# A change to a kernel

A Trainium2 kernel in Tile. Each change is traced through the code before it is run; then its result is given, and at the end why.

## The inputs

From the reference program:

~~~python
D_MODEL = 1024
BATCH = 1
SEQ = 512
DEPTH = 1
CHUNK = 64
Q_BLOCK = 128
EPS = 1e-6
DN_HEADS = 8
DN_DK = 128
DN_DV = 128
DN_CONV = 4
MLA_HEADS = 8
MLA_NOPE = 128
MLA_ROPE = 64
MLA_DV = 128
MLA_KV_RANK = 256
ROPE_THETA = 10000.0
D_FF = 2816
FFN_CONV = 3
DN_QK = DN_HEADS * DN_DK
DN_V = DN_HEADS * DN_DV
MLA_QD = MLA_HEADS * (MLA_NOPE + MLA_ROPE)
MLA_VD = MLA_HEADS * MLA_DV
IN_SPLITS = (DN_QK, DN_QK, DN_V, DN_V, DN_HEADS, DN_HEADS, MLA_QD, MLA_KV_RANK, MLA_ROPE, D_MODEL, D_MODEL)
D_IN = DN_QK * 2 + DN_V * 2 + DN_HEADS * 2 + MLA_QD + MLA_KV_RANK + MLA_ROPE + 2 * D_MODEL
PLE_DIM = 256
BRANCH_WIDTH = D_MODEL // 2
N_BRANCH = 4
SG_BLOCK = 128
SG_GROUPS = 4
SG_WIDTH = BRANCH_WIDTH
GLA_HEADS = 4
GLA_DK = 64
GLA_DV = BRANCH_WIDTH // GLA_HEADS
GLA_RANK = 16
GLA_TAU = 16.0
ATT_HEADS = 8
ATT_HD = BRANCH_WIDTH // ATT_HEADS
ATT_BAND = 9
MAX_REL = 256
REL_TABLE = CHUNK + MAX_REL
CONV_WIDTH = BRANCH_WIDTH
CONV_K = 31
D_FF_2 = 4 * D_MODEL
def setup_inputs(seed=0):
    out = dict(first_inputs(seed))
    for name, value in second_inputs(seed + 1).items():
        if name != "x":
            out[name + "_2"] = value
    return out
def setup_inputs(seed=0):
    import zlib
    import numpy as np
    out = dict(_drawn_inputs(seed))
    spreads = {}
    factors = {'norm1_w': 8.0,
     'dn_norm_w': 8.0,
     'mla_kv_norm_w': 8.0,
     'mla_w_uk': 3.143,
     'mla_q_norm_w': 8.0,
     'mla_k_norm_w': 8.0,
     'norm2_w': 7.398,
     'ffn_conv_b': 26.603,
     'sg_ln_g_2': 35.832,
     'sg_ln_b_2': 64.0,
     'gla_b_a_2': 16.563,
     'gla_norm_g_2': 31.984,
     'conv_dw_b_2': 70.896,
     'conv_ln_g_2': 200.0,
     'conv_ln_b_2': 200.0,
     'b_gate_2': 51.735,
     'norm3_g_2': 200.0,
     'b_ple_gate_2': 200.0,
     'norm1_g_2': 5.079,
     'sg_b_2': 25.296,
     'gla_w_a2_2': 4.927,
     'att_rel_bias_2': 31.533,
     'norm2_g_2': 8.0,
     'p_2': 8.0,
     'w_ple_gate_2': 8.0,
     'w_ple_2': 8.0}
    for name, (base, spread) in spreads.items():
        noise = np.random.default_rng([zlib.crc32(name.encode()), seed]).standard_normal(out[name].shape)
        drawn = base * np.exp(spread * noise) if base else spread * noise
        out[name] = __import__('jax').numpy.asarray(drawn.astype(out[name].dtype))
    for name, factor in factors.items():
        out[name] = (out[name] * factor).astype(out[name].dtype)
    return out
~~~

## The kernel

This version passes the check below. Parts that the changes do not touch are left out, as marked.

~~~python
from contextlib import ExitStack
import numpy as np
import concourse.bass as bass
import concourse.tile as tile
from concourse import mybir
F32 = mybir.dt.float32
F32R = mybir.dt.float32r
I32 = mybir.dt.int32
AF = mybir.ActivationFunctionType
ALU = mybir.AluOpType
AX = mybir.AxisListType
P = 128
T = 512
D = 1024
KD = 8
EPS = 1e-6
NEG = -1e30
VECS = [
    ("c", 8), ("b_ada", 48), ("norm1_w", 8), ("dn_conv", 96), ("dn_dt", 4), ("dn_alog", 4),
# ... lines 20 to 24 left out
VO = {}
# ... lines 26 to 30 left out
CONSTS = [
    ("ident", 128), ("ones", 128), ("cst", 4), ("inv", 1), ("sgn", 1),
# ... lines 33 to 37 left out
CO = {}
_o = 0
for _n, _c in CONSTS:
    CO[_n] = (_o, _c)
    _o += _c
NCST = _o
_o = 0
for _n, _c in DCONSTS:
    CO[_n] = (_o, _c)
# ... lines 47 to 52 stand in the diff
def constants():
    out = np.zeros((P, NCST), np.float32)
    outd = np.zeros((P, NDCST), np.float32)
    def put(name, a):
        o, n = CO[name]
        (outd if name in DNAMES else out)[:, o:o + n] = a
    j = np.arange(P)
    i64 = np.arange(64)
    half = j // 64
    put("ident", np.eye(P))
    put("ones", 1.0)
    put("bdones", half[:, None] == half[None, :])
    put("onesA", (half == 0)[:, None] * np.ones((1, P)))
    put("onesB", (half == 1)[:, None] * np.ones((1, P)))
# ... lines 67 to 76 left out
    put("eye16", np.eye(16).reshape(1, 256))
# ... lines 78 to 86 left out
def wtiles(w):
    k, n = w.shape
    return np.ascontiguousarray(w.reshape(k // P, P, n // P, P).transpose(2, 1, 0, 3))
def cols(v):
    return v.reshape(-1, P).T
def layout(i):
    a = {}
    a["xT"] = np.ascontiguousarray(i["x"][0].T.reshape(KD, P, T).transpose(1, 0, 2))
    a["pT"] = np.ascontiguousarray(i["p_2"][0, 0].T.reshape(2, P, T).transpose(1, 0, 2))
    a["pos"] = np.ascontiguousarray(i["positions"])
    a["consts"], a["dconsts"] = constants()
# ... lines 98 to 102 left out
    def halves(v):
        v = v.reshape(4, 2)
        return np.concatenate([np.broadcast_to(v[:, 0][None], (64, 4)), np.broadcast_to(v[:, 1][None], (64, 4))])
    parts = {
        "c": cols(i["c"][0]), "b_ada": cols(i["b_ada"][0]), "norm1_w": cols(i["norm1_w"][0]),
        "dn_conv": i["dn_conv_w"][0].reshape(4, 24, P).transpose(2, 1, 0).reshape(P, 96),
# ... lines 109 to 111 left out
        "qr": rope2(qn), "qrs": rope2s(qn), "kr": rope2(kn), "krs": rope2s(kn),
        "fcw": i["ffn_conv_w"][0].reshape(3, 22, P).transpose(2, 1, 0).reshape(P, 66),
        "fcb": cols(i["ffn_conv_b"][0]),
        "n1g": cols(i["norm1_g_2"][0]), "n2g": cols(i["norm2_g_2"][0]), "n3g": cols(i["norm3_g_2"][0]),
        "fg": cols(i["final_g_2"]), "bg": cols(i["b_gate_2"][0].reshape(-1)),
        "bple": cols(i["b_ple_gate_2"][0]),
        "cdw": i["conv_dw_w_2"][0].reshape(31, 4, P).transpose(2, 1, 0).reshape(P, 124),
        "cdb": cols(i["conv_dw_b_2"][0]), "clg": cols(i["conv_ln_g_2"][0]), "clb": cols(i["conv_ln_b_2"][0]),
        "gng": cols(i["gla_norm_g_2"][0]), "gba": cols(i["gla_b_a_2"][0]),
# ... lines 121 to 127 stand in the diff
    o = np.cumsum([0, 1024, 1024, 1024, 1024, 8, 8, 1536, 256, 64, 1024, 1024])
    q3 = w[:, o[6]:o[7]].reshape(D, 8, 192)
    a["w_dn"] = wtiles(w[:, :4096])
    a["w_misc"] = np.ascontiguousarray(
        np.concatenate([w[:, o[8]:o[9]], w[:, o[4]:o[6]]], axis=1).reshape(KD, P, 80).transpose(1, 0, 2))
    a["w_qn"] = wtiles(q3[:, :, :128].reshape(D, 1024))
    a["w_qr"] = wtiles(q3[:, :, 128:].reshape(D, 512))
    a["w_ckv"] = wtiles(w[:, o[7]:o[8]])
    a["w_gdn"] = wtiles(w[:, o[9]:o[10]])
    a["w_gml"] = wtiles(w[:, o[10]:o[11]])
    a["w_uk"] = wtiles(i["mla_w_uk"][0])
    a["w_uv"] = np.ascontiguousarray(i["mla_w_uv"][0].reshape(2, P, 4, 256).transpose(2, 1, 0, 3))
    for n in ("w_out_dn", "w_out_mla", "w_o"):
        a[n] = wtiles(i[n][0])
    a["ffn_up"] = wtiles(i["ffn_w_up"][0])
    a["ffn_down"] = wtiles(i["ffn_w_down"][0])
    w = i["w_in_2"][0]
    o = np.cumsum([0, 512, 512, 256, 256, 512, 512, 16, 512, 512, 512, 512, 512])
    def tok(m):
        return np.ascontiguousarray(m.reshape(KD, P, 2, 256).transpose(2, 1, 0, 3))
    for n, k in (("w_su", 0), ("w_gq", 2), ("w_gk", 3), ("w_gr", 5), ("w_aq", 7), ("w_ak", 8), ("w_ca", 10),
                 ("w_cg", 11)):
        a[n] = wtiles(w[:, o[k]:o[k + 1]])
    for n, k in (("w_sv", 1), ("w_gv", 4), ("w_av", 9)):
        a[n] = tok(w[:, o[k]:o[k + 1]])
    a["w_ga"] = np.ascontiguousarray(w[:, o[6]:o[7]].reshape(KD, P, 16).transpose(1, 0, 2))
    a["w_a2"] = np.ascontiguousarray(i["gla_w_a2_2"][0])
    a["sg_g"] = np.ascontiguousarray(i["sg_ln_g_2"])
    a["sg_bb"] = np.ascontiguousarray(i["sg_ln_b_2"])
    a["sg_w"] = np.ascontiguousarray(i["sg_w_2"][0].transpose(2, 0, 1))
    a["sg_b"] = np.ascontiguousarray(i["sg_b_2"][0].reshape(1, 512))
    r = i["att_rel_bias_2"][0]
    a["relp"] = np.ascontiguousarray(np.pad(r, ((0, 0), (64, 256)), mode="edge")[:, ::-1])
    a["w_br"] = np.stack([wtiles(i["w_branch_2"][0, n]) for n in range(4)])
    a["w_ga4"] = np.stack([wtiles(i["w_gate_2"][0, n]) for n in range(4)])
    a["w_out2"] = wtiles(i["w_out_2"][0])
    a["w_ff1"] = wtiles(i["w_ff1_2"][0])
    a["w_ff2"] = wtiles(i["w_ff2_2"][0])
    a["w_pg"] = wtiles(i["w_ple_gate_2"][0])
    a["w_ple"] = wtiles(i["w_ple_2"][0])
# ... lines 168 to 177 left out
def body(tc, A):
    with ExitStack() as ctx:
        _body(ctx, tc, A)
def _body(ctx, tc, A):
    nc = tc.nc
    PS = bass.MemoryType.PSUM
    def pool(name, bufs=1, space=None, side="left"):
        if space is None:
            return tc.tile_pool(name=name, bufs=bufs, side=side, reuse_waits="tile")
        return tc.tile_pool(name=name, bufs=bufs, space=space, reuse_waits="tile")
    const = ctx.enter_context(pool("const"))
    CS = const.tile([P, NCST], F32, name="CS")
    VS = const.tile([P, NV], F32, name="VS")
    mod = const.tile([P, 48], F32, name="mod")
    s1 = const.tile([P, KD], F32, name="s1")
    s2 = const.tile([P, KD], F32, name="s2")
    krraw = const.tile([64, T], F32, name="krraw")
    CH = 1024
    DC = [None]
    SP = [None]
    def C(name, i=0, n=None):
        o, m = CO[name]
        t = DC[0] if name in DNAMES else CS
        return t[:, o + i:o + (m if n is None else i + n)]
    def V(name, i=0, n=1):
        o, _ = VO[name]
        return VS[:, o + i:o + i + n]
    eps = C("cst", 0, 1)
    table = [None]
    before, group = [], []
    def after(i, others):
        for o in others:
            tc.add_manual_dep(i.ins, o.ins.name,
                              mybir.DependencyInfo(mybir.DependencyClass.NoSync, mybir.DependencyReason.DATA),
                              reason="table set order")
    def actf(func, **kw):
        if func not in (AF.Ln, AF.Exp):
            i = nc.scalar.activation(func=func, **kw)
            after(i, group)
            before.append(i)
            table[0] = None
            return i
        if table[0] is None:
            table[0] = tc.keep_in_program_order(nc.scalar.preload_act_table_set("natural_log_exp_and_others"))
            after(table[0], before)
            before.clear()
            group.clear()
        i = nc.scalar.activation(func=func, **kw)
        after(i, [table[0]])
        group.append(i)
        return i
    def acts(func, **kw):
        i = nc.scalar.activation(func=func, **kw)
        before.append(i)
        table[0] = None
        return i
    def rsqrt(pl, src, n, scale, bias):
# ... lines 235 to 237 left out
        nc.vector.tensor_scalar(out=a, in0=src, scalar1=scale, scalar2=bias, op0=ALU.mult, op1=ALU.add)
# ... lines 239 to 241 left out
        for _ in range(3):
            nc.vector.scalar_tensor_tensor(out=t, in0=y, scalar=-0.5, in1=y, op0=ALU.mult, op1=ALU.mult)
            nc.vector.tensor_tensor(out=t, in0=t, in1=a, op=ALU.mult)
            nc.vector.scalar_tensor_tensor(out=y, in0=t, scalar=1.5, in1=y, op0=ALU.add, op1=ALU.mult)
        return a, y
    def split_by(src, s, hi, lo):
        nc.scalar.activation(out=hi, in_=src, func=AF.Copy, scale=s)
        nc.vector.scalar_tensor_tensor(out=lo, in0=src, scalar=s, in1=hi.bitcast(F32), op0=ALU.mult, op1=ALU.subtract)
    def split(src, hi, lo):
        nc.scalar.activation(out=hi, in_=src, func=AF.Copy)
# ... lines 252 to 262 stand in the diff
        nc.sync.dma_start(out=raw[:, :m].rearrange("p (k c) -> p k c", k=kt), in_=src)
        split(raw[:, :m], hi[:, :m], lo[:, :m])
        return (hi[:, :m].rearrange("p (k c) -> p k c", k=kt), lo[:, :m].rearrange("p (k c) -> p k c", k=kt))
    def mm3(ps, wh, wl, xh, xl, start, stop):
        nc.tensor.matmul(ps, wh, xh, start=start, stop=False)
        nc.tensor.matmul(ps, wh, xl, start=False, stop=False)
        nc.tensor.matmul(ps, wl, xh, start=False, stop=stop)
    PSM = [None]
    def proj(w, xs, kt=KD, m=P, k0=0, ps=None, start=True, stop=True):
        xh, xl = xs
        wh, wl = w if isinstance(w, tuple) else wload(w, kt, m)
        if ps is None:
            ps = PSM[0].tile([P, T], F32, tag="mm", name="mm")
# ... lines 276 to 280 left out
    def ada_steps(pl):
        cb = pl.tile([P, D], F32, name="cb")
        nc.sync.dma_start(out=cb, in_=A["crow"].to_broadcast([P, D]))
        acts(func=AF.Silu, out=cb, in_=cb)
        def one(j):
            if j % 4 == 0:
                st["am"] = pl.tile([P, 4, 2], F32, tag="am", name="am", bufs=2)
            for jj in (j, j + 1):
                for q in range(2):
                    raw = pl.tile([P, T], F32, tag="adraw", name="adraw", bufs=2)
                    qs = slice(q * T, q * T + T)
                    nc.sync.dma_start(out=raw, in_=A["w_adaT"][12 + jj][:, qs])
                    nc.vector.tensor_tensor_reduce(out=raw, in0=raw, in1=cb[:, qs], scale=1.0, scalar=0.0,
                                                   op0=ALU.mult, op1=ALU.add, accum_out=st["am"][:, jj % 4, q:q + 1])
            if j % 4 == 2:
                o = mod[:, 14 + j:18 + j]
                nc.vector.tensor_tensor(out=o, in0=st["am"][:, :, 0], in1=st["am"][:, :, 1], op=ALU.add)
                nc.vector.tensor_tensor(out=o, in0=o, in1=V("b_ada", 14 + j, 4), op=ALU.add)
        st = {}
        return [lambda j=j: one(j) for j in range(0, 32, 2)]
    def rms_rstd(pl, pst, src, kt, n, eps_ap):
        ps = pst.tile([P, T], F32, tag="st", name="stps")
        acc = None
        for k in range(kt):
            sq = pl.tile([P, T], F32, tag="sq", name="sq", bufs=2)
            nc.scalar.activation(out=sq, in_=src(k), func=AF.Square)
            if k == 0:
                acc = sq
            elif k == 1:
                a2 = pl.tile([P, T], F32, tag="sqa", name="sqa", bufs=1)
                nc.vector.tensor_tensor(out=a2, in0=acc, in1=sq, op=ALU.add)
                acc = a2
            else:
                nc.vector.tensor_tensor(out=acc, in0=acc, in1=sq, op=ALU.add)
        nc.tensor.matmul(ps, C("ones"), acc, start=True, stop=True)
        r = pl.tile([P, T], F32, tag="rstd", name="rstd")
        actf(AF.Ln, out=r, in_=ps, scale=1.0 / n, bias=eps_ap)
        actf(AF.Exp, out=r, in_=r, scale=-0.5)
        return r
    SP[0] = ctx.enter_context(pool("stream", 3))
    actx = ExitStack()
    psx = ExitStack()
    PSM[0] = psx.enter_context(pool("psm", 2, PS))
    hp_ = actx.enter_context(pool("hp"))
# ... lines 325 to 414 stand in the diff
    eglA, eglB = small("eglA"), small("eglB")
    al, t1, t2 = small("al"), small("t1"), small("t2")
    ea = dB.tile([P, 4], F32, name="ea")
    bc4 = [P, 8, 4]
    mab = dA.tile([80, T], F32, tag="cacc", name="mab", bufs=2)
    def misc():
        mps = PS0.pop("misc")
        nc.scalar.activation(out=krraw, in_=mps[0:64], func=AF.Copy)
        nc.scalar.activation(out=mab[64:80], in_=mps[64:80], func=AF.Copy)
    def ab():
        aps = ppre.tile([P, T], F32, tag="pre", name="aps")
        selap = C("sel")
# ... lines 427 to 431 left out
        acts(func=AF.Tanh, out=beta, in_=apv[:, :, 4:8], scale=0.5)
        nc.vector.tensor_scalar(out=beta, in0=beta, scalar1=0.5, scalar2=0.5, op0=ALU.mult, op1=ALU.add)
        nc.vector.tensor_tensor(out=al, in0=apv[:, :, 0:4], in1=V("dn_dt", 0, 4).unsqueeze(1).to_broadcast(bc4),
                                op=ALU.add)
        actf(AF.Exp, out=ea, in_=V("dn_alog", 0, 4))
        nc.scalar.activation(out=t1, in_=al, func=AF.Abs)
        actf(AF.Exp, out=t1, in_=t1, scale=-1.0)
        actf(AF.Ln, out=t1, in_=t1, bias=C("cst", 1, 1))
# ... lines 440 to 443 left out
    def decay():
        gps = ppre.tile([P, T], F32, tag="pre", name="gps")
        Gf = G.rearrange("p c e -> p (c e)")
        for n, lh in enumerate(("trit", "bdones", "onesA", "onesB")):
            nc.tensor.matmul(gps[:, n * 32:n * 32 + 32], C(lh), Gf, start=True, stop=True)
# ... lines 449 to 451 left out
        actf(AF.Exp, out=egc, in_=gc)
        nc.vector.tensor_tensor(out=t1, in0=gv(1), in1=gc, op=ALU.subtract)
        actf(AF.Exp, out=kds, in_=t1)
        actf(AF.Exp, out=eglA, in_=gv(2))
        actf(AF.Exp, out=eglB, in_=gv(3))
    tri_b = C("tri").unsqueeze(1).to_broadcast([P, 8, 64])
    trin_b = C("trin").unsqueeze(1).to_broadcast([P, 8, 64])
# ... lines 459 to 461 left out
    Cl16 = dA.tile([P, 4, P], F32, name="Cl16")
    Cl32 = dA.tile([P, 4, P], F32, name="Cl32")
    nc.gpsimd.memset(Cl16, 0.0)
    nc.gpsimd.memset(Cl32, 0.0)
    ST = [dict() for _ in range(4)]
    bc = [P, 8, 64]
    def conv_silu(widx, dst):
        ps = PS0.pop(widx) if widx in PS0 else proj(A["w_dn"][widx], H)
        acc = dA.tile([P, T], F32, tag="cacc", name="cacc", bufs=2)
        nc.scalar.activation(out=acc, in_=ps, func=AF.Copy, scale=V("dn_conv", widx * 4 + 3))
        for s in range(1, 4):
            nc.vector.scalar_tensor_tensor(out=acc[:, s:], in0=ps[:, :T - s], scalar=V("dn_conv", widx * 4 + 3 - s),
                                           in1=acc[:, s:], op0=ALU.mult, op1=ALU.add)
        acts(func=AF.Silu, out=dst, in_=acc.rearrange("p (c t) -> p c t", t=64))
    def proj_steps(p):
        st = ST[p]
        def one(kind, h):
            if "KQ" not in st:
                st["KQ"] = kqp.tile([P, 8, 4, 64], F32, tag="KQ", name="KQ")
            if kind == 2 and "vf" not in st:
                st["vf"] = dA.tile([P, 8, 2, 64], F32, tag="vf", name="vf", bufs=2)
            if kind == 0:
                conv_silu(8 + 2 * p + h, st["KQ"][:, :, h])
            elif kind == 1:
# ... lines 486 to 489 left out
    def z_steps(p):
        st = ST[p]
        def one(h):
            zs = dB.tile([P, T], F32, tag=f"zs{h}", name=f"zs{h}")
            zps = proj(A["w_dn"][24 + 2 * p + h], H)
            acts(func=AF.Silu, out=zs, in_=zps)
            st[f"zs{h}"] = zs
        return [lambda h=h: one(h) for h in range(2)]
    def pre_steps(p):
        st = ST[p]
        def sums():
            ssp = pst.tile([P, T], F32, tag="st", name="ssp")
            for s in range(4):
                kind, h = divmod(s, 2)
                sq = dA.tile([P, 8, 64], F32, tag="dsq", name="dsq", bufs=2)
                nc.scalar.activation(out=sq, in_=st["KQ"][:, :, s], func=AF.Square)
                for c in range(8):
                    nc.tensor.matmul(ssp[64 * h:64 * h + 64, kind * 8 + c:kind * 8 + c + 1], sq[:, c],
                                     C("ones", 0, 1), start=True, stop=True)
# ... lines 509 to 522 left out
        def estep():
            GT = dA.tile([P, 8, 64], F32, tag="dsq", name="GT", bufs=2)
            nc.vector.tensor_tensor(out=GT, in0=tri_b, in1=G[:, :, p].unsqueeze(2).to_broadcast(bc), op=ALU.mult)
            gb = pst.tile([P, T], F32, tag="st", name="gb")
# ... lines 527 to 533 left out
            st["C"] = dA.tile([P, 8, 64], F32, tag="C", name="C")
            st["kd"], st["ut"], st["wt"], st["U"], st["X"], st["kp"], st["vt"] = [], [], [], [], [], [], []
        def kkstep(b):
            KQ, E, Cc = st["KQ"], st["E"], st["C"]
            kk = ppre.tile([P, 4, P], F32, tag="pre", name="kk")
# ... lines 539 to 558 left out
            tp = ppre.tile([P, 4, P], F32, tag="pre", name="tpk")
# ... lines 560 to 570 left out
            tp = ppre.tile([P, 4, P], F32, tag="pre", name="tpv")
# ... lines 572 to 614 left out
            pp = ppre.tile([P, 4, P], F32, tag="pre", name="pp")
# ... lines 616 to 618 left out
        def lvl_steps(b):
# ... lines 620 to 632 left out
                t["P"] = dA.tile([P, 4, P], F32, tag="Pb", name="Pb")
                pp = bdmm(Cl16, st["X"][b])
                nc.scalar.activation(out=t["P"], in_=pp, func=AF.Copy)
            def s1():
# ... lines 637 to 644 left out
                t["P"] = dA.tile([P, 4, P], F32, tag="Pb", name="Pb2")
# ... lines 646 to 665 left out
    def chain_steps(p):
        st = ST[p]
        def state(c):
            b, c4 = divmod(c, 4)
            if c == 0:
                st["o"] = dB.tile([P, 8, P], F32, tag="o", name="o")
                st["ss"] = dB.tile([P, 8], F32, tag="os", name="os", bufs=2)
                st["vn"] = st["ut"][0][:, 0]
                return
            S = st["S"]
# ... lines 676 to 686 left out
        def update(c):
            b, c4 = divmod(c, 4)
            o, vn, S = st["o"], st["vn"], st.get("S")
            if c < 7:
                Sn = dB.tile([P, 2, P], F32, tag="S", name="S", bufs=2)
                for h in range(2):
                    ss = psS.tile([P, P], F32, tag="S", name="ss")
                    nc.tensor.matmul(ss, st["kd"][b][64 * h:64 * h + 64, c4], vn[64 * h:64 * h + 64],
                                     start=True, stop=True)
                    if c == 0:
                        nc.vector.tensor_copy(out=Sn[:, h], in_=ss)
                    else:
                        egl = (eglA, eglB)[h]
                        nc.vector.scalar_tensor_tensor(out=Sn[:, h], in0=S[:, h], scalar=egl[:, c, p:p + 1],
                                                       in1=ss, op0=ALU.mult, op1=ALU.add)
# ... lines 702 to 704 left out
            nc.scalar.activation(out=o[:, c], in_=pc[:, 0], func=AF.Copy, scale=st["rq"][:, c:c + 1])
# ... lines 706 to 709 left out
            nc.scalar.activation(out=junk, in_=o[:, c], func=AF.Square, accum_out=st["ss"][:, c:c + 1])
        def post():
            o, os = st["o"], st["ss"]
            _, r = rsqrt(dB, os, 8, 1.0 / 128, EPS)
            nc.vector.tensor_tensor(out=o, in0=o, in1=r.unsqueeze(2).to_broadcast([P, 8, P]), op=ALU.mult)
            for b in range(2):
                tp = pch.tile([P, 4, P], F32, tag="c2", name="tpo")
                for c4 in range(4):
                    nc.tensor.transpose(tp[:, c4], o[:, 4 * b + c4], C("ident"))
                for h in range(2):
                    sl = slice(256 * b, 256 * b + 256)
                    nc.vector.scalar_tensor_tensor(
                        out=OA[:, 2 * p + h, sl].rearrange("p (c t) -> p c t", t=64), in0=tp[:, :, 64 * h:64 * h + 64],
                        scalar=V("dn_nw"), in1=st[f"zs{h}"][:, sl].rearrange("p (c t) -> p c t", t=64),
# ... lines 724 to 726 left out
    def gate_steps(wg, ms, tiles, alloc):
        def one(m):
            if m % 4 == 0:
                tiles.append(alloc())
            gp = proj(A[wg][m], H)
            acts(func=AF.Tanh, out=tiles[m // 4][:, m % 4], in_=gp, scale=0.5)
# ... lines 733 to 737 left out
    misc()
    for f in pj0[1:len(FIRST) - 1]:
        f()
    fpx.close()
    pch = dpx.enter_context(pool("pch", 1, PS))
    psS = dpx.enter_context(pool("psS", 2, PS))
    adas = ada_steps(dA)
    NADA = (0, 2, 2, 2, 4, 6)
    late = []
    for t in range(6):
# ... lines 748 to 750 left out
        if 1 <= t <= 4:
            pr, l0, l1 = pre_steps(t - 1)
        pj = pj0[len(FIRST) - 1:] if t == 0 else proj_steps(t) if t < 4 else gate_steps("w_gdn", range(4 * (t - 4), 4 * (t - 4) + 4), GT4, g_alloc)
        if t >= 2:
            pj[2:2] = z_steps(t - 2)
        na = NADA[t]
        ad, adas = adas[:na], adas[na:]
        merge((0, 0.9, ch), (0, 0.68, pr), (0.7, 1, l0), (0.04, 0.27, late), pj, (0, 0.5, ad), (0, 0.6, g0))
# ... lines 759 to 764 stand in the diff
    mctx = ExitStack()
    def ya_step(m):
        yp = proj(A["w_out_dn"][m], (OAs[:, 0], OAs[:, 1]))
        g = GT4[m // 4][:, m % 4]
        nc.vector.scalar_tensor_tensor(out=g, in0=g, scalar=1.0, in1=yp, op0=ALU.add, op1=ALU.mult)
    mpx = ExitStack()
    pst = mpx.enter_context(pool("mst", 1, PS))
    psc = mpx.enter_context(pool("psc", 2, PS))
    ptp = mpx.enter_context(pool("ptp", 1, PS))
    pov = mpx.enter_context(pool("pov", 1, PS))
# ... lines 775 to 782 left out
    def rope(raw, wn, wsn, dst, pl):
        sw = pl.tile([P, T], F32, tag="rsw", name="rsw", bufs=1)
        for b in range(4):
            s0 = 32 * (b ^ 1)
            nc.sync.dma_start(out=sw[32 * b:32 * b + 32], in_=raw[s0:s0 + 32])
        nc.vector.scalar_tensor_tensor(out=dst, in0=raw, scalar=V(wn), in1=cosT, op0=ALU.mult, op1=ALU.mult)
        nc.vector.scalar_tensor_tensor(out=sw, in0=sw, scalar=V(wsn), in1=sinT, op0=ALU.mult, op1=ALU.mult)
        nc.vector.tensor_tensor(out=dst, in0=dst, in1=sw, op=ALU.add)
    with pool("m0") as m0:
# ... lines 792 to 796 left out
        nc.vector.tensor_scalar(out=an, in0=tn, scalar1=C("inv"), scalar2=None, op0=ALU.mult)
# ... lines 798 to 803 left out
        actf(AF.Sin, out=sinT, in_=an)
        nc.scalar.activation(out=tn, in_=an, func=AF.Abs)
        actf(AF.Sin, out=cosT, in_=tn, scale=-1.0, bias=C("cst", 3, 1))
        nc.vector.tensor_scalar(out=sinT, in0=sinT, scalar1=C("sgn"), scalar2=None, op0=ALU.mult)
        ckv = m0.tile([P, 2, T], F32, name="ckv")
        for m in range(2):
            ps = proj(A["w_ckv"][m], H)
            nc.scalar.activation(out=ckv[:, m], in_=ps, func=AF.Copy)
        rs = rms_rstd(m0, pst, lambda k: ckv[:, k], 2, 256, eps)
        for m in range(2):
            nc.vector.scalar_tensor_tensor(out=ckv[:, m], in0=ckv[:, m], scalar=V("kvn", m), in1=rs,
                                           op0=ALU.mult, op1=ALU.mult)
            split(ckv[:, m], ckh[:, m], ckl[:, m])
# ... lines 817 to 819 left out
        nc.scalar.activation(out=ksq[0:64], in_=kr2[0:64], func=AF.Square)
        kro = m0.tile([P, T], F32, name="kro")
        rope(kr2, "kr", "krs", kro, m0)
        split(kro, krh, krl)
    yap = mctx.enter_context(pool("yap"))
    OAs = yap.tile([P, 2, KD, T], F32R, name="OAs")
    for h in range(8):
        split(OA[:, h], OAs[:, 0, h], OAs[:, 1, h])
    m2 = mctx.enter_context(pool("m2", 2))
    VT2 = kqp.tile([P, 2, 4, 2, P], F32, tag="KQ", name="VT2")
    MS = [dict() for _ in range(4)]
    def BLOCKS(sc, tr, pv):
        return [(sc, 0), (sc, 1), (tr, 0), (pv, 0), (tr, 1), (sc, 2), (pv, 1), (tr, 2), (sc, 3), (pv, 2), (tr, 3), (pv, 3)]
    def stageA(h):
        hp, hh = divmod(h, 2)
        st = MS[hp]
        rr = slice(64 * hh, 64 * hh + 64)
        def vstep():
            wh, wl = wload(A["w_uv"][hp], 2, 256)
            VT = VT2[:, hp % 2]
            for th in range(2):
                ps = PSM[0].tile([P, 2, 256], F32, tag="mm", name="vps")
# ... lines 842 to 848 left out
                nc.scalar.activation(out=VT[:, 2 * th:2 * th + 2].rearrange("p a h d -> p a (h d)"), in_=ps, func=AF.Copy)
            st["VT"] = VT
        def qrstep():
            qrr = m2.tile([P, T], F32, tag="qrr", name="qrr", bufs=1)
            ps = proj(A["w_qr"][hp], H)
            nc.scalar.activation(out=qrr, in_=ps, func=AF.Copy)
            qsq = m2.tile([P, T], F32, tag="qsq", name="qsq", bufs=1)
            nc.scalar.activation(out=qsq, in_=qrr, func=AF.Square)
# ... lines 857 to 863 left out
        def squares(src_ps):
            sq = m2.tile([P, T], F32, tag="msq", name="msq", bufs=1)
            nc.scalar.activation(out=sq, in_=src_ps, func=AF.Square)
            return sq
        def qstep():
            qps = proj(A["w_qn"][h], H)
            sq = squares(qps)
            nc.vector.tensor_tensor(out=sq[rr], in0=sq[rr], in1=st["qsq"][rr], op=ALU.add)
            s_ = pst.tile([P, T], F32, tag="st", name="mst")
            for b in range(4):
                nc.tensor.matmul(s_[:, b:b + 1], sq[:, b * P:b * P + P], C("ones", 0, 1), start=True, stop=True)
# ... lines 875 to 881 left out
        def kstep():
            kps = proj(A["w_uk"][h], (ckh, ckl), kt=2)
            sq = squares(kps)
            nc.vector.tensor_tensor(out=sq[0:64], in0=sq[0:64], in1=ksq[0:64], op=ALU.add)
            s_ = pst.tile([P, T], F32, tag="st", name="mst")
            nc.tensor.matmul(s_, C("ones"), sq, start=True, stop=True)
# ... lines 888 to 897 left out
        st = MS[hp]
# ... lines 899 to 945 left out
        acts(func=AF.Tanh, out=sgs[m], in_=gp, scale=0.5)
# ... lines 947 to 954 left out
    mctx.close()
    with pool("mx") as mx_:
        OBs = mx_.tile([P, 2, KD, T], F32R, name="OBs")
        MXs = mx_.tile([P, 2, KD, T], F32R, name="MXs")
        for h in range(8):
            split(OB[:, h], OBs[:, 0, h], OBs[:, 1, h])
# ... lines 961 to 971 left out
        rctx.close()
# ... lines 973 to 975 left out
        nc.sync.dma_start(out=X[:, 0:4], in_=A["xT"][:, 0:4])
        nc.sync.dma_start(out=X[:, 4:8], in_=A["xT"][:, 4:8])
        def norm_add(acc, k, sl=slice(0, T)):
            if k == 0:
                nc.scalar.activation(out=acc, in_=X[:, k], func=AF.Square)
            else:
                sq = nrm.tile([P, T], F32, tag="sq", name="sq", bufs=2)[:, sl]
                nc.scalar.activation(out=sq, in_=X[:, k, sl], func=AF.Square)
                nc.vector.tensor_tensor(out=acc[:, sl], in0=acc[:, sl], in1=sq, op=ALU.add)
        def norm_new():
            return nrm.tile([P, T], F32, tag="sqa", name="sqa")
        def norm_fin(acc, pst, power, n=D):
            ps = pst.tile([P, T], F32, tag="st", name="nps")
            nc.tensor.matmul(ps, C("ones"), acc, start=True, stop=True)
            r = nrm.tile([P, T], F32, tag="rstd", name="rstd")
            actf(AF.Ln, out=r, in_=ps, scale=1.0 / n, bias=eps)
            actf(AF.Exp, out=r, in_=r, scale=power)
            return r
        def xsplit(dst, k, g):
            nc.scalar.activation(out=dst[:, 0, k], in_=X[:, k], func=AF.Copy, scale=g)
            nc.vector.scalar_tensor_tensor(out=dst[:, 1, k], in0=X[:, k], scalar=g, in1=dst[:, 0, k].bitcast(F32),
                                           op0=ALU.mult, op1=ALU.subtract)
        plx = ExitStack()
# ... lines 999 to 1002 left out
        split(PT, PTs[:, 0], PTs[:, 1])
        acc = norm_new()
        for m in range(8):
            ps = proj(A["w_o"][m], (MXs[:, 0], MXs[:, 1]))
            nc.vector.scalar_tensor_tensor(out=X[:, m], in0=ps, scalar=mod[:, 16 + m:17 + m], in1=X[:, m],
                                           op0=ALU.mult, op1=ALU.add)
            norm_add(acc, m)
    actx.close()
    psm = PSM[0]
# ... lines 1012 to 1014 left out
    nc.vector.tensor_scalar(out=hs[:, 0:32], in0=V("bg", 0, 32), scalar1=0.5, scalar2=None, op0=ALU.mult)
    nc.vector.tensor_scalar(out=hs[:, 32:40], in0=V("bple", 0, 8), scalar1=0.5, scalar2=None, op0=ALU.mult)
    with pool("f2", 2) as f2, pool("fst", 1, PS) as pst:
        H2 = hx.tile([P, 2, KD, T], F32R, tag="H", name="H2")
        H2h, H2l = H2[:, 0], H2[:, 1]
        nc.vector.scalar_tensor_tensor(out=s2, in0=mod[:, 32:40], scalar=1.0, in1=V("norm2_w", 0, 8),
                                       op0=ALU.add, op1=ALU.mult)
        rstd = norm_fin(acc, pst, -0.5)
        for q in range(2):
            wh, wl = wload(A["w_ple"][4 * q:4 * q + 4].rearrange("m p k c -> p m k c"), 8, P)
            for m4 in range(4):
                ps = psm.tile([P, T], F32, tag="mm", name="plps")
# ... lines 1027 to 1029 left out
                nc.scalar.activation(out=pe, in_=ps, func=AF.Copy)
                nc.sync.dma_start(out=A["ple"][:, 4 * q + m4], in_=pe)
        for k in range(KD):
            h = f2.tile([P, T], F32, tag="nh", name="nh")
            nc.vector.scalar_tensor_tensor(out=h, in0=X[:, k], scalar=s2[:, k:k + 1], in1=rstd,
                                           op0=ALU.mult, op1=ALU.mult)
            nc.scalar.activation(out=H2h[:, k], in_=h, func=AF.Identity, bias=mod[:, 24 + k:25 + k])
            nc.vector.scalar_tensor_tensor(out=H2l[:, k], in0=h, scalar=mod[:, 24 + k:25 + k],
                                           in1=H2h[:, k].bitcast(F32), op0=ALU.add, op1=ALU.subtract)
        plx.close()
        with pool("f1") as f1:
            FF = f1.tile([P, 2, 22, T], F32R, name="FF")
            for f in range(22):
                pa = proj(A["ffn_up"][f], (H2h, H2l))
                fa = f2.tile([P, T], F32, tag="facc", name="facc")
                nc.scalar.activation(out=fa, in_=pa, func=AF.Identity, scale=V("fcw", f * 3 + 2), bias=V("fcb", f))
                for s in range(1, 3):
                    nc.vector.scalar_tensor_tensor(out=fa[:, s:], in0=pa[:, :T - s], scalar=V("fcw", f * 3 + 2 - s),
                                                   in1=fa[:, s:], op0=ALU.mult, op1=ALU.add)
                actf(AF.Gelu, out=fa, in_=fa)
                pv = proj(A["ffn_up"][22 + f], (H2h, H2l))
                nc.vector.tensor_tensor(out=fa, in0=pv, in1=fa, op=ALU.mult)
                split(fa, FF[:, 0, f], FF[:, 1, f])
            XU = hx.tile([P, 2, KD, T], F32R, tag="H", name="XU")
            acc = norm_new()
            for m in range(8):
                ps = None
                for k0, k1 in ((0, 8), (8, 15), (15, 22)):
                    ps = proj(A["ffn_down"][m][:, k0:k1], (FF[:, 0], FF[:, 1]), kt=k1 - k0, k0=k0, ps=ps,
                              start=(k0 == 0), stop=(k1 == 22))
                nc.vector.scalar_tensor_tensor(out=X[:, m], in0=ps, scalar=mod[:, 40 + m:41 + m], in1=X[:, m],
# ... lines 1061 to 1067 stand in the diff
    XN_ = (XN[:, 0], XN[:, 1])
    XU_ = (XU[:, 0], XU[:, 1])
    MG = x1p.tile([P, KD, T], F32, name="MG")
    sgp = bctx.enter_context(pool("sgp", 2))
    def tok_steps(w, dst_fn):
        ws = {}
        def one(hf, tb):
            if tb == 0:
                ws[hf] = [wload(w[hf][:, 4 * q:4 * q + 4], 4, 256) for q in range(2)]
            ps = psm.tile([P, T], F32, tag="mm", name="tps")
# ... lines 1078 to 1087 left out
    def branch_steps(n, Y, last=None):
        def one(m):
            gp = proj(A["w_ga4"][n, m], XN_)
            sg = sgp.tile([P, T], F32, tag="sg", name="bsg")
            acts(AF.Tanh, out=sg, in_=gp, scale=0.5, bias=hs[:, n * 8 + m:n * 8 + m + 1])
# ... lines 1093 to 1101 left out
    vax = ExitStack()
    vap = vax.enter_context(pool("vap", 1))
    va = vap.tile([P, 4, T], F32, name="va")
    avt = tok_steps(A["w_av"], lambda tb, sl, ps: nc.scalar.activation(out=va[:, tb, sl], in_=ps, func=AF.Copy))
    cx = ExitStack()
    cay = cx.enter_context(pool("cay", 1))
    cax = ExitStack()
    ca = cax.enter_context(pool("ca", 1))
    cpx = ExitStack()
    pst = cpx.enter_context(pool("cst", 1, PS))
    rstd1 = norm_fin(acc, pst, -0.5)
    cdh = ca.tile([P, 124], F32, name="cdh")
    nc.vector.tensor_scalar(out=cdh, in0=V("cdw", 0, 124), scalar1=0.5, scalar2=None, op0=ALU.mult)
    cps, ycs = {}, {}
    def conf_proj(m):
        raw = m < 2
        src = XU_ if raw else XN_
        gp = proj(A["w_cg"][m], src)
        sg = sgp.tile([P, T], F32, tag="sg", name="csg")
        if raw:
            nc.vector.tensor_tensor(out=sg, in0=gp, in1=rstd1, op=ALU.mult)
            acts(AF.Tanh, out=sg, in_=sg, scale=0.5)
        else:
            acts(AF.Tanh, out=sg, in_=gp, scale=0.5)
        ap_ = proj(A["w_ca"][m], src)
        cp = ca.tile([P, T + 30], F32, tag="cp", name="cp", bufs=4)
        nc.gpsimd.memset(cp[:, 0:30], 0.0)
        if raw:
# ... lines 1130 to 1134 left out
        nc.scalar.activation(out=yc, in_=cp[:, 30:], func=AF.Identity, scale=cdh[:, m * 31 + 30:m * 31 + 31],
                             bias=V("cdb", m))
        cps[m], ycs[m] = cp, yc
    def conv(m, r):
        for s in r:
# ... lines 1140 to 1142 left out
            if s == r[0]:
                tc.keep_in_program_order(i)
    def xn_steps():
        def one(k):
            h = ca.tile([P, T], F32, tag="nh", name="nh", bufs=2)
            nc.vector.scalar_tensor_tensor(out=h, in0=X[:, k], scalar=V("n1g", k), in1=rstd1, op0=ALU.mult, op1=ALU.mult)
            split(h, XN[:, 0, k], XN[:, 1, k])
# ... lines 1150 to 1160 left out
            YAD[0] = hx.tile([P, 2, 2, 4, T], F32R, tag="H", name="YAD")
# ... lines 1162 to 1179 left out
        acts(AF.Gelu_apprx_tanh, out=u[:, m], in_=ps)
    mvs = sa.tile([P, 4, 2], F32, name="mvs")
    def sln():
# ... lines 1183 to 1186 left out
        _, r = rsqrt(sa, mvs[:, :, 1], 4, 1.0, EPS)
# ... lines 1188 to 1194 left out
        ps = dst.tile([P, T], F32, tag="st", name="mxp")
# ... lines 1196 to 1232 left out
        ps = pst.tile([P, T], F32, tag="st", name="cps")
        for m in range(4):
            nc.tensor.matmul(ps, C("ones"), ycs[m], start=(m == 0), stop=(m == 3))
# ... lines 1236 to 1238 left out
    def conf_var():
        cacc = norm_new()
        for m in range(4):
            if m == 0:
                nc.scalar.activation(out=cacc, in_=ycs[0], func=AF.Square)
            else:
                sq = nrm.tile([P, T], F32, tag="sq", name="csq", bufs=2)
# ... lines 1246 to 1252 left out
        acts(AF.Silu, out=ycs[m], in_=ycs[m], scale=V("clg", m), bias=V("clb", m))
# ... lines 1254 to 1263 left out
    pst = gst
# ... lines 1265 to 1268 left out
        ps = gst.tile([P, T], F32, tag="st", name="zps")
# ... lines 1270 to 1274 left out
        actf(AF.Exp, out=zb, in_=zb, scale=-1.0)
        actf(AF.Ln, out=zb, in_=zb, bias=C("cst", 1, 1))
# ... lines 1277 to 1285 left out
        actf(AF.Exp, out=za, in_=za)
        actf(AF.Exp, out=tot, in_=tot)
# ... lines 1288 to 1292 left out
        tp = gst.tile([P, 4, P], F32, tag="st", name="tpg")
# ... lines 1294 to 1314 left out
        op_ = gst.tile([P, 4, P], F32, tag="st", name="ogp")
# ... lines 1316 to 1323 left out
    def g_norm():
        _, r = rsqrt(gs, ost.rearrange("p a h -> p (a h)"), 16, 1.0 / 128, EPS)
# ... lines 1326 to 1333 left out
        acts(AF.Tanh, out=rg, in_=ps, scale=0.5)
# ... lines 1335 to 1339 left out
        tp = gst.tile([P, 4, P], F32, tag="st", name="tpo2")
# ... lines 1341 to 1391 left out
        st = {}
# ... lines 1393 to 1452 left out
    HN = hx.tile([P, 2, KD, T], F32R, tag="H", name="HN")
    acc = norm_new()
# ... lines 1455 to 1462 left out
    with pool("lp", 1) as lp, pool("lp2", 2) as lp2, pool("hst", 2, PS) as pst:
# ... lines 1464 to 1466 left out
        with pool("hp3", 1) as hp3:
            for half in range(2):
# ... lines 1469 to 1475 left out
                if half == 1:
                    HG = hx.tile([P, 2, KD, T], F32R, tag="H", name="HG")
                    acc = norm_new()
# ... lines 1479 to 1491 left out
        acc = norm_new()
        rstd = nrm.tile([P, T], F32, name="rstdf")
# ... lines 1494 to 1506 left out
            ps = pst.tile([P, T], F32, tag="st", name="nps")[:, :w]
            nc.tensor.matmul(ps, C("ones"), acc[:, sl], start=True, stop=True)
# ... lines 1509 to 1524 left out
            gp = psm.tile([P, T], F32, tag="mm", name="gph")[:, :T // 2]
# ... lines 1526 to 1537 left out
def kernel(**inputs):
# ... lines 1539 to 1541 left out
    arrays, A = {}, {}
    for name, a in layout({k: np.asarray(v) for k, v in inputs.items()}).items():
        arrays[f"in_{name}"] = a
        A[name] = nc.dram_tensor(f"in_{name}", a.shape, mybir.dt.from_np(a.dtype), kind="ExternalInput").ap()
    A["scr"] = nc.dram_tensor("scr", (4, 3, 64, 16, 16), F32, kind="Internal").ap()
    A["toep"] = nc.dram_tensor("toep", (8, P, T), F32, kind="Internal").ap()
# ... lines 1548 to 1554 left out
~~~

## The check

Each version is built for the chip and then run in the instruction-level simulator with its race detector on. The run must end, and the outputs must be finite and agree with the reference within bounds. A version can fail by a data race, a semaphore race, a deadlock, NaN or inf, wrong values, a read of memory that it has not written, or a refusal by the build. The simulator fills memory that was never written with NaN and refuses most reads of bytes that still belong to an earlier tile. Tile gives a tile its slot at its first write; tiles of one tag take their slots in the order in which the code first writes them, while other ready work may be reordered; a deadlock over slots is found when the kernel is built.

## Change 1, to the kernel above

~~~diff
--- before.py
+++ after.py
@@ -47,6 +47,7 @@
     _o += _c
 NDCST = _o
 DNAMES = {_n for _n, _ in DCONSTS}
+WARM = 18
 C1 = 6.28125
 C2 = 0.0019350051879882812
 C3 = float(np.float32(2 * np.pi - C1 - C2))
@@ -121,7 +122,7 @@
     }
     a["vecs"] = np.ascontiguousarray(np.concatenate([parts[n] for n, _ in VECS], axis=1))
     wa = i["w_ada"][0]
-    a["w_ada1"] = wtiles(wa[:, D:D + T])
+    a["w_ada1"] = np.ascontiguousarray(wa[:, D:D + T].reshape(4, 2, P, T).transpose(0, 2, 1, 3))
     a["w_adaT"] = np.ascontiguousarray(np.delete(wa.T.reshape(12, 4, P, D), 2, axis=0).reshape(44, P, D))
     a["crow"] = np.ascontiguousarray(i["c"][0].reshape(1, D))
     w = i["w_in"][0]
@@ -252,11 +253,12 @@
         nc.vector.tensor_tensor(out=lo, in0=src, in1=hi.bitcast(F32), op=ALU.subtract)
     def wload(src, kt, n, own=None):
         sp = SP[0]
-        raw = sp.tile([P, CH], F32, tag="raw", name="raw", bufs=2)
         if own is None:
+            raw = sp.tile([P, CH], F32, tag="raw", name="raw", bufs=2)
             hi = sp.tile([P, CH], F32R, tag="hi", name="hi")
             lo = sp.tile([P, CH], F32R, tag="lo", name="lo")
         else:
+            raw = own.tile([P, CH], F32, tag="ad", name="praw", bufs=15)
             hi = own.tile([P, CH], F32R, tag="phi", name="phi", bufs=len(FIRST))
             lo = own.tile([P, CH], F32R, tag="plo", name="plo", bufs=len(FIRST))
         m = kt * n
@@ -325,90 +327,103 @@
     H2t = hp_.tile([P, 2, KD, T], F32R, name="H")
     H = (H2t[:, 0], H2t[:, 1])
     rctx = ExitStack()
-    FIRST = (8, "misc", 9, 0, 1)
+    FIRST = ("misc", 8, 9, 0, 1)
     dpx = ExitStack()
     pst = dpx.enter_context(pool("pst", 1, PS))
     ppre = dpx.enter_context(pool("ppre", 1, PS))
     fpx = ExitStack()
     pfirst = fpx.enter_context(pool("pfirst", 3, PS))
+    pz = fpx.enter_context(pool("pz", 1, PS))
     PS0 = {}
+    dcx = ExitStack()
+    dcp = dcx.enter_context(pool("dcp"))
+    DCt = dcp.tile([P, NDCST], F32, name="DC")
+    DC[0] = DCt
     with pool("w0", 1) as w0:
         nc.sync.dma_start(out=VS, in_=A["vecs"])
         X0 = w0.tile([P, KD, T], F32, name="X0")
         nc.sync.dma_start(out=X0[:, 0:4], in_=A["xT"][:, 0:4])
+        nc.sync.dma_start(out=X0[:, 4:8], in_=A["xT"][:, 4:8])
+        nc.sync.dma_start(out=CS, in_=A["consts"])
+        wz = w0.tile([P, P + T], F32R, name="wz")
+        nc.gpsimd.memset(wz.bitcast(F32), 0.0)
+        zps = pz.tile([P, T], F32, tag="z", name="zero")
+        for _ in range(WARM):
+            nc.tensor.matmul(zps, wz[:, 0:P], wz[:, P:], start=True, stop=True)
+        csil = w0.tile([P, KD], F32, name="csil")
+        acts(func=AF.Silu, out=csil, in_=V("c", 0, 8))
+        def ad_tile():
+            return w0.tile([P, D], F32, tag="ad", name="ad", bufs=15)
+        row_ps = pst.tile([P, T], F32, tag="st", name="adrow")
+        for q in range(4):
+            raw = ad_tile().rearrange("p (k c) -> p k c", k=2)
+            nc.sync.dma_start(out=raw, in_=A["w_ada1"][q])
+            for k in range(2):
+                nc.tensor.matmul(row_ps[0:1], csil[:, 2 * q + k:2 * q + k + 1], raw[:, k],
+                                 start=(q + k == 0), stop=(q == 3 and k == 1))
+        row = w0.tile([1, T], F32, name="adrow0")
+        nc.scalar.activation(out=row, in_=row_ps[0:1], func=AF.Copy)
+        colp = pz.tile([P, T], F32, tag="z", name="adcol")
+        for i in range(4):
+            nc.tensor.matmul(colp[:, i:i + 1], row[:, i * P:i * P + P], C("ones")[0:1, 0:1], start=True, stop=True)
         cb = w0.tile([P, D], F32, name="cb0")
         nc.sync.dma_start(out=cb, in_=A["crow"].to_broadcast([P, D]))
-        nc.sync.dma_start(out=CS, in_=A["consts"])
-        nc.sync.dma_start(out=X0[:, 4:8], in_=A["xT"][:, 4:8])
-        csil = w0.tile([P, KD], F32, name="csil")
-        acts(func=AF.Silu, out=csil, in_=V("c", 0, 8))
         acts(func=AF.Silu, out=cb, in_=cb)
         am = w0.tile([P, 16], F32, name="am0")
-        adc = ppre.tile([P, T], F32, tag="pre", name="adc")
-        def ad_tile():
-            return w0.tile([P, D], F32, tag="ad", name="ad", bufs=10)
         def on_dve(j, m):
             raw = ad_tile()
             nc.sync.dma_start(out=raw, in_=A["w_adaT"][j])
             nc.vector.tensor_tensor_reduce(out=raw, in0=raw, in1=cb, scale=1.0, scalar=0.0,
                                            op0=ALU.mult, op1=ALU.add, accum_out=am[:, m:m + 1])
-        def on_pe(k):
-            raw = ad_tile().rearrange("p (k c) -> p k c", k=KD)
-            nc.sync.dma_start(out=raw, in_=A["w_ada1"][k])
-            for kk in range(KD):
-                nc.tensor.matmul(adc[:, k:k + 1], raw[:, kk], csil[:, kk:kk + 1], start=(kk == 0), stop=(kk == KD - 1))
-        def mods(k):
-            nc.vector.tensor_tensor(out=mod[:, k:k + 2], in0=am[:, k:k + 2], in1=V("b_ada", k, 2), op=ALU.add)
-            src = adc if k < 4 else am[:, 8:16]
-            nc.vector.tensor_tensor(out=mod[:, 8 + k:10 + k], in0=src[:, k:k + 2], in1=V("b_ada", 8 + k, 2), op=ALU.add)
-            nc.vector.scalar_tensor_tensor(out=s1[:, k:k + 2], in0=mod[:, 8 + k:10 + k], scalar=1.0,
-                                           in1=V("norm1_w", k, 2), op0=ALU.add, op1=ALU.mult)
+        def sadd(out, a, b):
+            nc.vector.tensor_tensor(out=out, in0=a, in1=b, op=ALU.add)
+        acc = w0.tile([P, T], F32, name="acc0")
+        for k in range(KD):
+            sq = acc if k == 0 else w0.tile([P, T], F32, tag="sq", name="sq", bufs=2)
+            nc.scalar.activation(out=sq, in_=X0[:, k], func=AF.Square)
+            if k:
+                sadd(acc, acc, sq)
+        ss = ppre.tile([P, T], F32, tag="pre", name="ssx")
+        nc.tensor.matmul(ss, C("ones"), acc, start=True, stop=True)
+        rstd = w0.tile([P, T], F32, name="rstd")
+        actf(AF.Ln, out=rstd, in_=ss, scale=1.0 / D, bias=eps)
+        actf(AF.Exp, out=rstd, in_=rstd, scale=-0.5)
         W0 = {}
         def first_w(i):
             if i == "misc":
                 W0[i] = wload(A["w_misc"], KD, 80, w0)
             else:
                 W0[i] = wload(A["w_dn"][i], KD, P, w0)
-            PS0[i] = (PSM[0] if len(PS0) < 2 else pfirst).tile([P, T], F32, tag="mm", name="mm")
-        ss = pst.tile([P, T], F32, tag="st", name="ssx")
+            PS0[i] = (PSM[0] if i in FIRST[:2] else pfirst).tile([P, T], F32, tag="mm", name="mm")
+        sadd(mod[:, 8:12], colp[:, 0:4], V("b_ada", 8, 4))
+        nc.vector.scalar_tensor_tensor(out=s1[:, 0:4], in0=mod[:, 8:12], scalar=1.0, in1=V("norm1_w", 0, 4),
+                                       op0=ALU.add, op1=ALU.mult)
+        order = {0: 8, 1: 9, 2: "misc", 3: 0, 4: 1}
         for k in range(KD):
-            sq = w0.tile([P, T], F32, tag="sq", name="sq", bufs=3)
-            nc.scalar.activation(out=sq, in_=X0[:, k], func=AF.Square)
-            nc.tensor.matmul(ss, C("ones"), sq, start=(k == 0), stop=(k == KD - 1))
-        rstd = w0.tile([P, T], F32, name="rstd")
-        actf(AF.Ln, out=rstd, in_=ss, scale=1.0 / D, bias=eps)
-        actf(AF.Exp, out=rstd, in_=rstd, scale=-0.5)
-        for k in range(0, KD, 2):
-            for kk in (k, k + 1):
-                if kk < 4:
-                    on_pe(kk)
-                else:
-                    on_dve(4 + kk, 8 + kk)
-                on_dve(kk, kk)
-            if k == 0:
-                first_w(FIRST[0])
-                first_w(FIRST[1])
-            elif k // 2 + 1 < len(FIRST):
-                first_w(FIRST[k // 2 + 1])
-            mods(k)
-            for kk in (k, k + 1):
-                nc.vector.tensor_tensor(out=X0[:, kk], in0=X0[:, kk], in1=rstd, op=ALU.mult)
-                nc.scalar.activation(out=X0[:, kk], in_=X0[:, kk], func=AF.Identity, scale=s1[:, kk:kk + 1],
-                                     bias=mod[:, kk:kk + 1])
-                split(X0[:, kk], H[0][:, kk], H[1][:, kk])
+            if k >= 4:
+                on_dve(4 + k, 8 + k)
+                sadd(mod[:, 8 + k:9 + k], am[:, 8 + k:9 + k], V("b_ada", 8 + k))
+                nc.vector.scalar_tensor_tensor(out=s1[:, k:k + 1], in0=mod[:, 8 + k:9 + k], scalar=1.0,
+                                               in1=V("norm1_w", k), op0=ALU.add, op1=ALU.mult)
+            on_dve(k, k)
+            sadd(mod[:, k:k + 1], am[:, k:k + 1], V("b_ada", k))
+            nc.vector.tensor_tensor(out=X0[:, k], in0=X0[:, k], in1=rstd, op=ALU.mult)
+            nc.scalar.activation(out=X0[:, k], in_=X0[:, k], func=AF.Identity, scale=s1[:, k:k + 1],
+                                 bias=mod[:, k:k + 1])
+            split(X0[:, k], H[0][:, k], H[1][:, k])
+            if k < len(FIRST):
+                first_w(order[k])
         for k in range(KD):
             for i in FIRST:
                 o = PS0[i][:80] if i == "misc" else PS0[i]
                 mm3(o, W0[i][0][:, k], W0[i][1][:, k], H[0][:, k], H[1][:, k], k == 0, k == KD - 1)
+        nc.sync.dma_start(out=DCt, in_=A["dconsts"])
     oap = rctx.enter_context(pool("oap", 1, side="right"))
     kqp = rctx.enter_context(pool("kqp", 3, side="right"))
     OA = oap.tile([P, KD, T], F32, tag="oab", name="OA")
     dctx = ExitStack()
     dA = dctx.enter_context(pool("dA"))
     dB = dctx.enter_context(pool("dB"))
-    DCt = dA.tile([P, NDCST], F32, name="DC")
-    DC[0] = DCt
-    nc.sync.dma_start(out=DCt, in_=A["dconsts"])
     def small(name):
         return dB.tile([P, 8, 4], F32, name=name)
     beta, G, gc, egc, kds = small("beta"), small("G"), small("gc"), small("egc"), small("kds")
@@ -759,6 +774,7 @@
         late = l1
     dpx.close()
     dctx.close()
+    dcx.close()
     OB = oap.tile([P, KD, T], F32, tag="oab", name="OB")
     PI = 3.1415925
     yg = rctx.enter_context(pool("yg2", 1, side="right"))
@@ -1061,7 +1077,6 @@
                                                op0=ALU.mult, op1=ALU.add)
                 norm_add(acc, m)
                 xsplit(XU, m, V("n1g", m))
-    nc.sync.dma_start(out=A["toep"], in_=bass.AP(A["relp"].tensor, 128, [[640, 8], [-1, P], [1, T]]))
     bctx = ExitStack()
     x1p = bctx.enter_context(pool("x1p", 1))
     XN = x1p.tile([P, 2, KD, T], F32R, name="XN")
~~~

### Trace

1. The hunks, in the diff's order.
 - `WARM = 18` is a new constant.
 - `w_ada1` becomes a (4, 128, 2, 512) array.
 - In `wload`, the `own` path takes `raw` from tag "ad" of `w0` (15 slots).
 - The prologue has a new `FIRST` order, pool `pz` (1 bank) and pool `dcp` holding `DCt`. It adds warm matmuls on `wz`, the `adrow`/`adcol` PSUM path and a per-k loop, and moves `ss` to `ppre`. The `dconsts` DMA moves.
 - `dcx.close()` is added after `dctx.close()`.
 - The DMA `nc.sync.dma_start(out=A["toep"], in_=bass.AP(A["relp"].tensor, ...))` is deleted.

2. `w_ada1` layout. Columns 1024..1535 are reshaped (4, 2, P, T) and transposed (0, 2, 1, 3), so `A["w_ada1"][q]` is [128, 2, 512] and row block 2q+k sits at `raw[:, k]`. The stationary operand is `csil[:, 2 * q + k]`, the same block of c. First trip: block 0, start true. Middle trip q=2, k=0: block 4, start false. Last trip q=3, k=1: block 7, stop true. `q + k == 0` holds once only, so no second start clears the sum. The 512-column output on one partition fills one 2 KiB bank, which is legal.

3. Row to columns. `row` is [1, 512], written by ScalarE. Trip i uses `row[:, i*128:i*128+128]` (K=1, M=128) against `C("ones")[0:1, 0:1]` and writes `colp[:, i:i+1]`. Does start=True on trip 1 damage trip 0? The Trainium skill's PSUM page says a first matmul clears the bits of the bank and leaves the data. Nothing accumulates on these columns, so all four values survive. `sadd(mod[:, 8:12], colp[:, 0:4], ...)` has one PSUM input, as VectorE requires.

4. Modulation indices. `w_adaT` drops group 2 of twelve, so its tiles 8..11 are original tiles 12..15. At k=4, `on_dve(8, 12)` fills `am[:, 12]`, and `mod[:, 12]` reads it. At k=7, `on_dve(11, 15)` fills `am[:, 15]`. `on_dve(k, k)` covers 0..7 for k=0..7. Columns 8..11 come from step 3. `s1[:, 0:4]` is written before the loop and `s1[:, 4..7]` inside it, each before its `Identity`. The indices close.

5. Tag "ad": 4 + 12 + 5 = 21 tiles in 15 slots. Can tile 16 wait on itself? It can take the first slot, held by `raw` of q=0, whose readers are two matmuls needing only `csil` and that DMA. Tile 21 can take the slot of tile 6, again an early reader. Weight tiles release after `split`, which needs no H. No cycle appears. "phi" and "plo" have five slots for five weights.

6. PSUM banks: psm 2, pst 1, ppre 1, pfirst 3, pz 1, total 8. `zps` and `colp` share the single z slot; `zps` has no reader, so it frees after 18 matmuls. `fpx.close()` frees four banks before `pch` 2 and `psS` 2. "misc" and 8 take psm; 9, 0, 1 take pfirst's three. With `order` {8, 9, misc, 0, 1}, every key of `FIRST` has a weight before the final matmul loop, since k reaches 4. The banks fit.

7. Warm operands. `wz.bitcast(F32)` is memset over all 640 columns by GpSimd in SBUF, and both matmul slices lie inside it. No unwritten bytes are read, and GpSimd touches no PSUM here. The Trainium skill does not say that a zeroed float32r tile needs another producer.

8. `DCt` lifetime. `dcp` opens before `w0`, `dA` and `dB`, and closes after `dctx`, so the left-side order nests. `DCt` was freed with `dctx` before; it now dies one line later. Its DMA is issued at the end of the `w0` block; the prologue's `C` calls use "ones" and "cst", and CS is loaded before both. The names in the omitted constant lists cannot be checked, but `ident`, `ones` and `cst` are in CONSTS.

9. Norm sum. `acc` is the square for k=0 and `sadd(acc, acc, sq)` adds seven more; one matmul with `ones` then gives the total in `ss`, which feeds Ln with scale 1/1024. The sum equals the earlier accumulated one.

10. Space in `w0`: X0 16 KiB, ad 60, phi and plo 40, sq 4, acc, rstd and row 6, cb 4, wz 2.5, near 132.5 KiB. Stream (32) and H (32) plus `krraw` 2 give about 198.5 KiB. CS, VS and DCt come on top, and their widths are partly left out, so the total cannot be formed against about 208 KiB. A refusal stays possible but is not shown.

11. The deleted DMA. `A["toep"]` is declared `kind="Internal"`, shape (8, 128, 512), so it does not come from the host. `A["relp"]` is an input, padded and reversed for exactly the skewed read `[[640, 8], [-1, P], [1, T]]` of the deleted line. Is there a new writer under that name? The added lines of every hunk write VS, X0, CS, cb, DCt, `ad` tiles and PSUM; none names `toep`. The printed unchanged lines hold no other writer either. An unseen second writer would have made the deleted DMA redundant; nothing printed shows one.

12. Who reads it? The declaration and the host preparation remain, and the tensor serves the relative bias of the attention branch, whose load falls in omitted lines after this point. That load would fetch 8×128×512 floats nobody stored. The simulator fills such memory with NaN, so the bias added to the scores is undefined at first read.

13. Weighing. Steps 2 to 9 close. Step 10 is an open possibility of a build refusal. Step 11 is the strongest and does not depend on schedule: the producer of an internal DRAM tensor is gone with no replacement shown. The forecast is that the bias load reads DRAM never written, with NaN downstream as the same fault's other face.

Verdict before the run: it reads memory that it has not written, or goes out of bounds (chance of passing: 14 in 100).

### Result

The version produced NaN or inf.

~~~text
NonfiniteError: toep has 65536 nan elements, 100%
~~~

## Trying a fix

Step 11 found it: the deleted DMA was the only printed writer of the Internal tensor `toep`. The message's 65536 NaN elements, 100%, equal one head's 128 × 512 slice of (8, P, T). A repair must fill all eight heads from `relp` before the bias loads; the old place does.

~~~diff
--- before.py
+++ after.py
@@ -1078,4 +1078,5 @@
                 norm_add(acc, m)
                 xsplit(XU, m, V("n1g", m))
+    nc.sync.dma_start(out=A["toep"], in_=bass.AP(A["relp"].tensor, 128, [[640, 8], [-1, P], [1, T]]))
     bctx = ExitStack()
     x1p = bctx.enter_context(pool("x1p", 1))
~~~

The restored line writes all 8 × 128 × 512 elements of `toep` ahead of its readers in program order, exactly as in the passing version, and takes no SBUF or PSUM. The build already accepted the new prologue, so the space total of step 10 is settled. What remains is a wrong value or race that the NaN stop hid; steps 2 to 9 found none. Chance of passing: 93 in 100.

The patched version passed the check.

The run confirms that `toep` now has its contents before the loads; the patched version was not run on a chip. The patch cures the fault by supplying the missing data. It gives up the removal of the DMA from its old place, a part of the change, and keeps the rest of the change. The check met those hunks only together, so none is proven alone. Where the loads stand is left out.

## Why change 1 failed

The deciding rule comes from the check's description and the code: an internal DRAM tensor needs a writer before its first read, since the host fills only the inputs. Before the change, the DMA from `A["relp"]` protected the bias loads by writing all eight heads. A chip would be harmed too, though this was not run: the load would return whatever bytes lie in HBM, not the relative-bias table.

The trace in hindsight. The forecast named the right cause; the verdict called it a read of unwritten memory, and the result is counted as NaN. Step 11 decided it. Its list of what the added lines write is inexact: the DMAs into `VS` and `cb` are unchanged lines, and the added lines also write, among others, `wz`, `csil`, `row`, `am`, `acc`, `sq`, `rstd`, `mod`, `s1`, `H` and, through `first_w`, the weight tiles. None of these is `toep`, so its conclusion stands. Step 12 rested on left-out lines for the reader, and the message confirms that `toep` is read unwritten. One false point in step 12: "That load would fetch 8×128×512 floats" gives the whole tensor, 524288 elements, while the message counts one head. Step 13 named NaN as the fault's other face, and NaN is the form reported. Step 10 left a build refusal open; the run reached the simulator, so space did fit. The patched version also keeps the rewritten prologue, warm matmuls and `dcp` pool, and its pass is in line with steps 2 to 9.

To carry over. When a change deletes a DMA into an internal DRAM tensor, search the whole new version, unchanged lines included, for writes that cover what each remaining load reads and come before it, however far the deletion stands from the main edit. If such writes stand and store the same contents, or if no load remains, the deletion leaves no read without its data.
